# A change to a kernel

A Trainium2 kernel in Tile. Each change is traced through the code before it is run; then its result is given, and at the end why.

## The inputs

From the reference program:

~~~python
D_MODEL = 1024
BATCH = 1
SEQ = 2048
DEPTH = 1
DEC_BATCH = 8
DEC_SEQ = 4
PAST_LEN = 8192
PAGE_SIZE = 128
HEAD_DIM = 64
N_HEADS = 8
ATTN_WIDTH = N_HEADS * HEAD_DIM
POOL_WIDTH = D_MODEL // 2
POOL_WINDOWS = (2, 4, 8, 16)
N_POOL_GROUPS = len(POOL_WINDOWS)
POOL_GROUP = POOL_WIDTH // N_POOL_GROUPS
POOL_HIST = max(POOL_WINDOWS) - 1
D_MIX = ATTN_WIDTH + POOL_WIDTH
PROJ_WIDTH = 3 * ATTN_WIDTH + POOL_WIDTH
DIL_PATTERNS = ((128, 1), (512, 4), (2048, 16))
N_STRIDED = 128
MAX_WINDOW = 2048
Q_BLOCK = 128
D_FF = 2816
CONV_WIDTH = 3
EPS = 1e-6
NEG = -1e30
kernel_name = 'hybrid_dilated_attn_pool_convffn_step'
_drawn_inputs = setup_inputs
def setup_inputs(seed: int = 0) -> dict:
    key = jax.random.key(seed)
    ks = jax.random.split(key, 20)
    f32 = jnp.float32
    wb = min(MAX_WINDOW, PAST_LEN)
    def nrm(k, shape, scale):
        return jax.random.normal(k, shape, f32) * scale
    return {
        'x_prompt': nrm(ks[0], (BATCH, SEQ, D_MODEL), 1.0),
        'x_sample': nrm(ks[1], (DEC_BATCH, DEC_SEQ, D_MODEL), 1.0),
        'cache_k': nrm(ks[2], (DEPTH, DEC_BATCH, wb, N_HEADS, HEAD_DIM), 1.0),
        'cache_v': nrm(ks[3], (DEPTH, DEC_BATCH, wb, N_HEADS, HEAD_DIM), 1.0),
        'state_pool': nrm(ks[4], (DEPTH, DEC_BATCH, POOL_HIST, POOL_WIDTH), 1.0),
        'state_ffn_conv': nrm(ks[5], (DEPTH, DEC_BATCH, CONV_WIDTH - 1, 2 * D_FF), 1.0),
        'g_attn_norm': 1.0 + nrm(ks[6], (DEPTH, D_MODEL), 0.02),
        'w_in': nrm(ks[7], (DEPTH, D_MODEL, PROJ_WIDTH), D_MODEL ** -0.5),
        'g_q': 1.0 + nrm(ks[8], (DEPTH, N_HEADS, HEAD_DIM), 0.02),
        'g_k': 1.0 + nrm(ks[9], (DEPTH, N_HEADS, HEAD_DIM), 0.02),
        'w_pool': nrm(ks[10], (DEPTH, N_POOL_GROUPS, POOL_GROUP, POOL_GROUP), POOL_GROUP ** -0.5),
        'pool_scale': 1.0 + nrm(ks[11], (DEPTH, POOL_WIDTH), 0.02),
        'w_out': nrm(ks[12], (DEPTH, D_MIX, D_MODEL), D_MIX ** -0.5),
        'g_ffn_norm': 1.0 + nrm(ks[13], (DEPTH, D_MODEL), 0.02),
        'w_up': nrm(ks[14], (DEPTH, D_MODEL, 2 * D_FF), D_MODEL ** -0.5),
        'conv_w': nrm(ks[15], (DEPTH, CONV_WIDTH, 2 * D_FF), CONV_WIDTH ** -0.5),
        'conv_b': nrm(ks[16], (DEPTH, 2 * D_FF), 0.02),
        'w_down': nrm(ks[17], (DEPTH, D_FF, D_MODEL), D_FF ** -0.5),
    }
def setup_inputs(seed=0):
    import zlib
    import numpy as np
    out = dict(_drawn_inputs(seed))
    spreads = {}
    factors = {'g_attn_norm': 2.707,
     'g_q': 21.479,
     'g_k': 8.074,
     'pool_scale': 4.819,
     'g_ffn_norm': 7.553,
     'conv_b': 14.396}
    for name, (base, spread) in spreads.items():
        noise = np.random.default_rng([zlib.crc32(name.encode()), seed]).standard_normal(out[name].shape)
        drawn = base * np.exp(spread * noise) if base else spread * noise
        out[name] = __import__('jax').numpy.asarray(drawn.astype(out[name].dtype))
    for name, factor in factors.items():
        out[name] = (out[name] * factor).astype(out[name].dtype)
    return out
~~~

## The kernel

This version passes the check below. Parts that the changes do not touch are left out, as marked.

~~~python
import numpy as np
from contextlib import ExitStack
import concourse.bass as bass
import concourse.tile as tile
from concourse import mybir
from concourse._compat import with_exitstack
from concourse.masks import make_identity
F32 = mybir.dt.float32
F32R = mybir.dt.float32r
AF = mybir.ActivationFunctionType
ALU = mybir.AluOpType
AX = mybir.AxisListType
PSUM = bass.MemoryType.PSUM
DRAM = bass.MemoryType.DRAM
P = 128
S = 2048
DM = 1024
KT = DM // P
H = 8
DH = 64
AW = H * DH
DILS = (1, 4, 16)
SB, SN = 8, 4
NSMP = SB * SN
FF = 2816
NF = FF // P
EPS = 1e-6
BIG = 1e32
CH = 512
NCHUNK = S // CH
OW = 2 * DH + 4
PB = 2 * P
GROUPS = (4, 4, 4, 4, 3, 3)
def f32(ap):
    return ap.bitcast(F32)
@with_exitstack
def kernel_body(ctx, tc, ins, cst, outs):
# ... lines 38 to 51 left out
    cv = cache_v[0].rearrange("b s h d -> b s (h d)")
    const = ctx.enter_context(tc.tile_pool(name="const", bufs=1))
    psum = ctx.enter_context(tc.tile_pool(name="psum", bufs=1, space=PSUM))
    dram = ctx.enter_context(tc.tile_pool(name="dram", bufs=1, space=DRAM))
    ident = const.tile([P, P], F32, name="ident")
    make_identity(nc, ident)
    mhalf = const.tile([P, H], F32, name="mhalf")
    nc.vector.memset(mhalf, -0.5)
    mix_s = const.tile([P, 4, 2 * NSMP], F32R, name="mix_s")
    qT_hi = dram.tile([AW, S], F32, name="qT_hi")
    qT_lo = dram.tile([AW, S], F32, name="qT_lo")
    kT_hi = dram.tile([AW, S], F32, name="kT_hi")
    kT_lo = dram.tile([AW, S], F32, name="kT_lo")
    v_s = dram.tile([S, AW], F32, name="v_s")
    pl_hi = dram.tile([AW, S], F32, name="pl_hi")
    pl_lo = dram.tile([AW, S], F32, name="pl_lo")
    q_smp = dram.tile([NSMP, AW], F32, name="q_smp")
    k_smp = dram.tile([SB, SN - 1 + SN, AW], F32, name="k_smp")
    v_smp = dram.tile([SB, SN - 1 + SN, AW], F32, name="v_smp")
    o_s = [dram.tile([S, 4, OW], F32, name=f"o_s{p}") for p in range(3)]
    h_s = dram.tile([S, DM], F32, name="h_s")
    hn_hi = dram.tile([DM, S], F32, name="hn_hi")
    hn_lo = dram.tile([DM, S], F32, name="hn_lo")
    def rms_scale(pool, sumsq, n, width):
        rows = sumsq.shape[0]
        ms = pool.tile([rows, n], F32, tag=f"ms{n}", name="ms", bufs=2)
        nc.vector.tensor_scalar(out=ms, in0=sumsq, scalar1=1.0 / width, scalar2=EPS, op0=ALU.mult, op1=ALU.add)
        r = pool.tile([rows, n], F32, tag=f"rs{n}", name="rs", bufs=2)
        nc.gpsimd.tensor_tensor(out=r, in0=ms, in1=mhalf[:rows, :n], op=ALU.pow)
        return r
    def norm_rows(pool, xt, g_bc, bufs, tag="xn"):
        rows = xt.shape[0]
        xn = pool.tile([rows, DM], F32, tag=tag, name="xn", bufs=bufs)
        ss = pool.tile([rows, 1], F32, tag="ss", name="ss", bufs=2)
        nc.scalar.activation(xn, xt, AF.Square, accum_out=ss)
        r = rms_scale(pool, ss, 1, DM)
        if g_bc is None:
            nc.scalar.activation(xn, xt, AF.Copy, scale=r)
        else:
            nc.vector.scalar_tensor_tensor(out=xn, in0=xt, scalar=r, in1=g_bc[:rows], op0=ALU.mult, op1=ALU.mult)
        return xn
    def split(hi, lo, src):
        nc.scalar.copy(hi, src)
        nc.vector.tensor_tensor(out=lo, in0=src, in1=f32(hi), op=ALU.subtract)
    def transpose_split(src, hi, lo):
        n = src.shape[0]
        for h in range(2):
            tp = psum.tile([P, 4, P], F32, tag="tp", name="tp", bufs=4)
            for k in range(4):
                kk = 4 * h + k
                nc.tensor.transpose(tp[:, k, :n], src[:, kk * P:(kk + 1) * P], ident[:n, :n])
            split(hi[:, 4 * h:4 * h + 4, :], lo[:, 4 * h:4 * h + 4, :], tp[:, :, :n])
    def sum_halves(ps, out):
        nc.scalar.copy(out, ps[NSMP:2 * NSMP])
        nc.vector.tensor_tensor(out=out, in0=out, in1=ps[:NSMP], op=ALU.add)
        return out
    TERMS = ((0, 0), (0, 1), (1, 0))
    class Later:
        def __init__(self):
            self.n, self.due = 0, []
        def after(self, k, fn):
            self.due.append((self.n + k, fn))
        def burst(self):
            self.n += 1
            while True:
                now = [x for x in self.due if x[0] <= self.n]
                if not now:
                    break
                self.due = [x for x in self.due if x[0] > self.n]
                for _, fn in now:
                    fn()
        def flush(self):
            while self.due:
                self.burst()
    def qk_tile():
        return pq.tile([P, 3, S], F32R, tag="QK", name="QK", bufs=2)
    def load_qk(h, qk, cols):
        rows = slice(h * DH, (h + 1) * DH)
        Q, KH, KL = (qk[:, i, cols] for i in range(3))
        nc.sync.dma_start(f32(Q[0:DH]), qT_hi[rows, cols])
        nc.sync.dma_start(f32(Q[DH:P]), qT_lo[rows, cols])
        for half in range(2):
            hr = slice(half * DH, (half + 1) * DH)
            nc.sync.dma_start(f32(KH[hr]), kT_hi[rows, cols])
            nc.sync.dma_start(f32(KL[hr]), kT_lo[rows, cols])
    def bias_table(h):
        tab = pq.tile([P, 3, 2 * P], F32, tag="tab", name="tab", bufs=2)
        nc.gpsimd.tensor_scalar(out=tab, in0=base, scalar1=2.0 ** -(h + 1), scalar2=None, op0=ALU.mult)
        return tab
    def value_tile(pool, tag):
        t = pool.tile([P, 16, P + 2], F32, tag=tag, name="V", bufs=3 if tag == "V" else 1)
        nc.gpsimd.memset(t[:, :, 0:1], 1.0)
        nc.gpsimd.memset(t[:, :, P + 1:P + 2], 1.0)
        return t
    def load_v(hp, p, t, blocks=slice(0, 16)):
        vs = v_s[:, hp * P:(hp + 1) * P]
        d = t[:, :, 1:P + 1]
        if p == 0:
            nc.sync.dma_start(d[:, blocks], vs.rearrange("(n i) f -> i n f", i=P)[:, blocks])
        elif p == 1:
            for J in range(4):
                nc.sync.dma_start(d[:, 4 * J:4 * J + 4, :], vs[J * CH:(J + 1) * CH].rearrange("(i c) f -> i c f", c=4))
        else:
            nc.sync.dma_start(d, vs.rearrange("(i c) f -> i c f", c=16))
    rows_of = {}
    stv = state_ffn_conv[0].rearrange("b r c -> (b r) c")
    def param_load(j):
        n = 2 * NF if j < 4 else 2 * SB
        row = rows_of[j] = p2.tile([2 * NF, 4 * P], F32, tag="row", name="row", bufs=3)
        if j < 4:
            src = conv_b if j == 3 else conv_w[0, j:j + 1]
            nc.sync.dma_start(row[:, 0:P], src.rearrange("l (c p) -> (l c) p", p=P))
        else:
            nc.sync.dma_start(row[:n], stv[:, (j - 4) * 4 * P:(j - 3) * 4 * P])
    def param_turn(j):
        row = rows_of.pop(j)
        tp = psum.tile([P, 4, P], F32, tag="tp", name="tpc", bufs=4)
        if j < 4:
            n = 2 * NF
            nc.tensor.transpose(tp[:, 0, :n], row[:, 0:P], ident[:n, :n])
            nc.vector.tensor_copy(cw[:, j, :], tp[:, 0, :n])
        else:
            n = 2 * SB
            for c in range(4):
                nc.tensor.transpose(tp[:, c, :n], row[:n, c * P:(c + 1) * P], ident[:n, :n])
            nc.vector.tensor_copy(stT[:, 4 * j - 16:4 * j - 12, 0:n], tp[:, :, :n])
    evac = [0]
    def store_o(p, hp, O, half):
        eng = nc.sync
        dst = o_s[p][:, hp, :]
        s = slice(8 * half, 8 * half + 8)
        if p == 0:
            eng.dma_start(dst.rearrange("(n i) f -> i n f", i=P)[:, s], O[:, s])
        elif p == 1:
            for J in (2 * half, 2 * half + 1):
                eng.dma_start(dst[J * CH:(J + 1) * CH].rearrange("(i c) f -> i c f", c=4),
                                  O[:, 4 * J:4 * J + 4, :])
        else:
            eng.dma_start(dst.rearrange("(i c) f -> i c f", c=16)[:, s], O[:, s])
    def load_head(h):
        qk, tab = qk_tile(), bias_table(h)
        load_qk(h, qk, slice(0, S))
        heads[h] = (*(qk[:, i, :] for i in range(3)), tab)
    pair_v, pair_o, heads = {}, {}, {}
    def next_v(hp, p):
        pair_v[hp, p] = value_tile(p2, "V")
        load_v(hp, p, pair_v[hp, p])
    def views(h, p, idx):
        r = DILS[p]
        blk, c = divmod(idx, r)
        q, kh, kl = (x.rearrange("p (j c) -> p c j", c=r)[:, c, :] for x in heads[h][:3])
        lo = blk - 1 if blk else 0
        return (q[:, blk * P:(blk + 1) * P], kh[:, lo * P:(blk + 1) * P], kl[:, lo * P:(blk + 1) * P],
                ([idx - r] if blk else []) + [idx])
    state = {}
    def scores(it):
        h, p, pr = it
        tab = heads[h][3]
        if pr % 4 == 0:
            state["st"] = pq.tile([P, 8], F32, tag="st", name="st", bufs=4)
        st = state["st"]
        Sp = psum.tile([P, 2, 2 * P], F32, tag="mm", name="Sp", bufs=4)
        Pt = pq.tile([P, 2, 2 * P], F32, tag="P", name="Pt", bufs=4)
        blocks = []
        for s in range(2):
# ... lines 217 to 222 left out
            T = pq.tile([P, 2 * P], F32, tag="T", name="T", bufs=4)
# ... lines 224 to 228 left out
    def turn(it, res):
        st, Pt, blocks = res
        tp = psum.tile([P, 4, P], F32, tag="tp", name="tp2", bufs=4)
        for j, (s, i4, n, b, m) in enumerate(blocks):
            nc.tensor.transpose(tp[:, j, :], Pt[:, s, n * P:(n + 1) * P], ident)
        PT = pq.tile([P, 4, P], F32, tag="PTs", name="PTs", bufs=4)
        if evac[0] % 4:
            nc.vector.tensor_copy(PT[:, :len(blocks)], tp[:, :len(blocks)])
        else:
            nc.scalar.copy(PT[:, :len(blocks)], tp[:, :len(blocks)])
        evac[0] += 1
        return PT
    def values(it, res, PT):
# ... lines 242 to 244 left out
        if h2 == 0 and pr == 0 and h + p:
            pair_o[p] = p2.tile([P, 16, OW], F32, tag="O", name="O", bufs=3)
        O = pair_o[p]
        if pr % 2 == 0:
            state["Op"] = psum.tile([P, 4, DH + 1], F32, tag="tp", name="Op", bufs=4)
# ... lines 250 to 262 left out
    AHEAD = 8
    attn, PTs = {}, {}
    def advance(i):
        if i < len(items):
            attn[i] = scores(items[i])
        if 0 <= i - 2 < len(items):
            PTs[i - 2] = turn(items[i - 2], attn[i - 2])
        if 0 <= i - 3 < len(items):
            values(items[i - 3], attn.pop(i - 3), PTs.pop(i - 3))
    right = ExitStack()
    pw = right.enter_context(tc.tile_pool(name="pw", bufs=1, side="right"))
    with tc.tile_pool(name="p1", bufs=1) as p1:
        W = [(p1 if j == 2 else pw).tile([P, 2, KT, AW], F32R, name=f"W{j}") for j in range(4)]
        g_b = [p1.tile([P, AW], F32, name=f"g_b{j}") for j in range(2)]
        w_pl = p1.tile([P, 2, 4, P], F32R, name="w_pl")
        spT = p1.tile([P, 4, SB * 15], F32, name="spT")
        gcol = p1.tile([P, KT], F32, name="gcol")
        pscale = p1.tile([P, 4], F32, name="pscale")
        icnt = p1.tile([P, 16], F32, name="icnt")
        def load_x(t):
            xt = p1.tile([P if t >= 0 else NSMP, DM], F32, tag="x", name="x", bufs=2)
            nc.sync.dma_start(xt, xp[t * P:(t + 1) * P, :] if t >= 0 else xs)
            return xt
        def rows_to_cols(dst, src, n):
            row = p1.tile([KT, P], F32, tag="t", name="row", bufs=4)
            nc.sync.dma_start(row[:n], src)
            tp = psum.tile([P, 4, P], F32, tag="tp", name="tpr", bufs=4)
            nc.tensor.transpose(tp[:, 0, :n], row[:n], ident[:n, :n])
            nc.vector.tensor_copy(dst, tp[:, 0, :n])
# ... lines 292 to 294 left out
        def load_w(j):
            for k0 in range(0, KT, 2):
                if j == 0 and k0 >= 4:
                    raws = [p1.tile([P, AW], F32, tag="t", name="raw1", bufs=4) for _ in range(2)]
                    for i, r in enumerate(raws):
                        nc.sync.dma_start(r, wv[:, k0 + i, j * AW:(j + 1) * AW])
                else:
                    raw = p1.tile([P, 2, AW], F32, tag="ue", name="raw", bufs=2)
# ... lines 303 to 309 left out
        def norm_gains():
            for j, g in enumerate((g_q, g_k)):
                nc.sync.dma_start(g_b[j], g.rearrange("l h d -> l (h d)").to_broadcast([P, AW]))
            nc.vector.tensor_scalar(out=g_b[0], in0=g_b[0], scalar1=-(DH ** -0.5), scalar2=None, op0=ALU.mult)
        def pool_parameters():
            nc.sync.dma_start(icnt, c_icnt)
            rows_to_cols(pscale, pool_scale.rearrange("l (g p) -> (l g) p", p=P), 4)
            wp = p1.tile([P, 4, P], F32, tag="t", name="wp", bufs=4)
            nc.sync.dma_start(wp, w_pool[0].rearrange("g c d -> c g d"))
            split(w_pl[:, 0], w_pl[:, 1], wp)
            sp = p1.tile([SB * 15, AW], F32, tag="t", name="sp", bufs=4)
            nc.sync.dma_start(sp, state_pool[0].rearrange("b r c -> (b r) c"))
            tp = psum.tile([P, 4, P], F32, tag="tp", name="tps", bufs=4)
# ... lines 323 to 325 left out
            zero = p1.tile([SB, 3, AW], F32, tag="ue", name="zero", bufs=2)
# ... lines 327 to 330 left out
        later = Later()
        def prep(t):
            xt = first[t] if t in first else load_x(t)
            return norm_rows(p1, xt, None, 1)
        def prep_sample(xn):
            xh = p1.tile([P, KT, 2 * NSMP], F32R, tag="xh", name="xhs", bufs=2)
            transpose_split(xn, xh[:, :, :NSMP], xh[:, :, NSMP:])
            return xh
        def prep_t(xn):
            xh = p1.tile([P, 2, KT, P], F32R, tag="xh", name="xh", bufs=2)
            transpose_split(xn, xh[:, 0], xh[:, 1])
            return xh
        def project(t, j, xh):
            ps = psum.tile([P, AW], F32, tag="mm", name="ps", bufs=4)
            if t < 0:
# ... lines 346 to 349 left out
                ps = sum_halves(ps, p1.tile([NSMP, AW], F32, tag="t", name="sm", bufs=4))
# ... lines 351 to 358 left out
        def tp4(src):
            tp = psum.tile([P, 4, P], F32, tag="tp", name="tp", bufs=4)
            n = src.shape[0]
            for k in range(4):
                nc.tensor.transpose(tp[:, k, :n], src[:, k * P:(k + 1) * P], ident[:n, :n])
            return tp
        def finish_v(t, j, ps):
            if t < 0:
                nc.sync.dma_start(nvs, ps)
                nc.sync.dma_start(v_smp[:, 3:, :], ps)
            else:
                v = p1.tile([P, AW], F32, tag="t", name="v", bufs=4)
                nc.scalar.copy(v, ps)
                nc.sync.dma_start(v_s[t * P:(t + 1) * P, :], v)
                nc.sync.dma_start(nv[t * P:(t + 1) * P, :], v)
        def finish_qk(t, j, ps):
            rows = P if t >= 0 else NSMP
            a = p1.tile([rows, AW], F32, tag="t", name="a", bufs=4)
            a3 = a.rearrange("p (h d) -> p h d", d=DH)
            nc.scalar.activation(a, ps, AF.Square)
            ssq = p1.tile([rows, H], F32, tag="ssq", name="ssq", bufs=2)
# ... lines 380 to 394 left out
        def spill_qk(t, j, a):
            tp = tp4(a)
            for i, dst in enumerate(((qT_hi, qT_lo), (kT_hi, kT_lo))[j]):
                s = p1.tile([P, 4, P], F32R, tag="qkh", name="qkh", bufs=3)
                if i == 0:
                    hi = s
                    nc.scalar.copy(hi, tp)
                else:
                    nc.vector.tensor_tensor(out=s, in0=tp, in1=f32(hi), op=ALU.subtract)
                nc.sync.dma_start(dst.rearrange("(a p) t -> p a t", p=P)[:, :, t * P:(t + 1) * P], f32(s))
        def window_sums(cur, g, pick, tag, shape, n):
            sh = 1
            while sh < (2 << g):
                nxt = p1.tile(shape, F32, tag=tag, name="sum", bufs=4)
                lo = 2 * sh - 1
                nc.vector.tensor_tensor(out=pick(nxt, lo, n), in0=pick(cur, lo, n), in1=pick(cur, lo - sh, n - sh),
                                        op=ALU.add)
                cur, sh = nxt, 2 * sh
            return cur
        def mix_group(g, d, n, hi, lo, lag, done=None):
            dh = p1.tile([P, 2, PB], F32R, tag="dh", name="dh", bufs=2)
            split(dh[:, 0, :n], dh[:, 1, :n], d[:, :n])
            later.after(lag, lambda: mix_product(g, dh, n, hi, lo, done))
        def mix_product(g, dh, n, hi, lo, done):
            ps = psum.tile([P, AW], F32, tag="mm", name="pp", bufs=4)
            for i, (a, b) in enumerate(TERMS):
                nc.tensor.matmul(ps[:, :n], w_pl[:, b, g, :], dh[:, a, :n], start=i == 0, stop=i == 2)
            nc.scalar.activation(hi, ps[:, :n], AF.Copy, scale=pscale[:, g:g + 1])
            nc.vector.scalar_tensor_tensor(out=lo, in0=ps[:, :n], scalar=pscale[:, g:g + 1], in1=f32(hi),
                                           op0=ALU.mult, op1=ALU.subtract)
            if done:
                done()
        def finish_u(t, j, ps):
            u = ps
            if t >= 0:
                u = p1.tile([P, AW], F32, tag="t", name="u", bufs=4)
                nc.scalar.copy(u, ps)
            later.after(1, lambda: pool_tile(t, u))
        def pool_tile(t, u):
            tp = tp4(u)
            if t < 0:
                us = p1.tile([P, 4, SB, 19], F32, tag="ue", name="us", bufs=2)
                nc.vector.tensor_copy(us[:, :, :, 0:15], spT.rearrange("p g (b r) -> p g b r", r=15))
                nc.vector.tensor_copy(us[:, :, :, 15:19], tp[:, :, :NSMP].rearrange("p g (b n) -> p g b n", n=SN))
                for g in range(4):
                    cur = window_sums(us[:, g], g, lambda x, a, b: x[:, :, a:b], "cv", [P, SB, 19], 19)
                    d = p1.tile([P, SB, SN], F32, tag="cv", name="ds", bufs=4)
# ... lines 442 to 445 left out
                usc = p1.tile([P, 4, SB * 15], F32, tag="ue", name="usc", bufs=2)
# ... lines 447 to 450 left out
            if s == 0:
                ue = p1.tile([P, 4, 15 + PB], F32, tag="ue", name="ue", bufs=2)
# ... lines 453 to 465 left out
        def pool_group(t, g, ue):
            c0 = (t - 1) * P
            if True:
                cur = window_sums(ue[:, g], g, lambda x, a, b: x[:, a:b], "cv", [P, 15 + PB], 15 + PB)
                d = p1.tile([P, PB], F32, tag="cv", name="d", bufs=4)
                nc.vector.scalar_tensor_tensor(out=d, in0=cur[:, 15:15 + PB], scalar=0.5 ** (g + 1),
# ... lines 472 to 476 left out
                m = p1.tile([P, 2, PB], F32R, tag="mx", name="mx", bufs=2)
                def store():
                    for i, dst in enumerate((pl_hi, pl_lo)):
                        nc.sync.dma_start(dst[g * P:(g + 1) * P, c0:c0 + PB], f32(m[:, i]))
                mix_group(g, d, PB, m[:, 0], m[:, 1], 1, store)
        def store_pool(src, n, dst):
            tp = psum.tile([P, 4, P], F32, tag="tp", name="tpn", bufs=4)
            for g in range(4):
                nc.tensor.transpose(tp[:n, g, :], src[:, g, :], ident)
            o = p1.tile([P, AW], F32, tag="t", name="np", bufs=4)
            nc.vector.tensor_copy(o[:n], tp[:n].rearrange("p g c -> p (g c)"))
            nc.sync.dma_start(dst, o[:n])
        xn = prep(-1)
        load_w(0)
        xh0 = {-1: prep_sample(xn)}
        first[0] = load_x(0)
        norm_gains()
        xn = prep(0)
        for j in range(4):
            project(-1, j, xh0[-1])
            if j == 0:
                xh0[0] = prep_t(xn)
            if j == 2:
                pool_parameters()
            if j < 3:
                load_w(j + 1)
            if j == 3:
                xn = prep(1)
            project(0, j, xh0[0])
        xh = prep_t(xn)
        NT = S // P
        for t in range(1, NT - 2):
            xn = prep(t + 1)
            for j in range(4):
                project(t, j, xh)
                if j == 1:
                    nxt = prep_t(xn)
            xh = nxt
        xn = prep(NT - 1)
        ends = {NT - 2: xh}
        for t, j in ((0, 3), (1, 3), (0, 0), (1, 0), (0, 1), (1, 1)):
            if (t, j) == (1, 3):
                ends[NT - 1] = prep_t(xn)
            project(NT - 2 + t, j, ends[NT - 2 + t])
        right.close()
        right = ctx.enter_context(ExitStack())
        pq = right.enter_context(tc.tile_pool(name="pq", bufs=1, side="right", reuse_waits="tile"))
        base = pq.tile([P, 3, 2 * P], F32, name="base")
# ... lines 525 to 532 left out
        pair_o[0] = pq.tile([P, 16, OW], F32, name="O_first")
        later.flush()
        load_qk(0, qk, slice(3 * CH, S))
        load_v(0, 0, pair_v[0, 0], slice(12, 16))
        for i in range(AHEAD):
            advance(i)
    const2 = ctx.enter_context(tc.tile_pool(name="const2", bufs=1, reuse_waits="tile"))
    cw = const2.tile([P, 4, 2 * NF], F32, name="cw")
    stT = const2.tile([P, 2 * NF, 2 * SB + 2], F32, name="stT")
    TM = CH + NSMP
    ph = ctx.enter_context(tc.tile_pool(name="ph", bufs=1, reuse_waits="tile"))
    def h_tiles():
        return [ph.tile([P, KT, TM], F32R, tag=f"h{i}", name=f"h{i}", bufs=1) for i in range(2)]
    def act_tile(i):
        return (p4 if i % 2 else ph).tile([P, 2, 4, CH], F32R, tag="act", name="act", bufs=1)
    def load_pool(c):
        mB = act_tile(c)
        for i, src in enumerate((pl_hi, pl_lo)):
            nc.sync.dma_start(f32(mB[:, i]), src.rearrange("(g p) t -> p g t", p=P)[:, :, c * CH:(c + 1) * CH])
        return mB
    mBs = {}
    wov = w_out0.rearrange("(k p) f -> p k f", p=P)
    with tc.tile_pool(name="p2", bufs=1, reuse_waits="tile") as p2:
# ... lines 556 to 559 left out
        for i in range(AHEAD, len(items) + 3):
            if i < len(items):
                h, p, pr = items[i]
                if (i == AHEAD or h and p == 0 and pr == 3) and h + 1 < H:
                    load_head(h + 1)
                if h % 2 == 1 and h + 1 < H and p > 0 and pr == 4:
                    next_v((h + 1) // 2, p - 1)
                if h % 2 == 0 and h and p == 0 and pr == 4:
                    next_v(h // 2, 2)
                j, r = divmod(i - 24, 8)
                if r == 0 and 0 <= j < 15:
                    param_load(j)
                if r == 5 and 0 < j < 16:
                    param_turn(j - 1)
                if h == 6 and (8 * p + pr) % 3 == 0:
                    for k in ((8 * p + pr) // 3,):
                        raw = p2.tile([P, CH], F32, tag="row", name="rawo", bufs=3)
                        nc.sync.dma_start(raw, wov[:, k, 0:CH])
                        split(wo0[0][:, k, 0:CH], wo0[1][:, k, 0:CH], raw)
                if (h, p, pr) == (7, 2, 0):
                    mBs[0] = load_pool(0)
            advance(i)
    right.close()
    with tc.tile_pool(name="p4", bufs=1, reuse_waits="tile") as p4:
        later = Later()
        def raw_tile():
            return p4.tile([P, KT, P], F32, tag="raw", name="raw", bufs=3)
        def w_tile():
            return p4.tile([P, 2, KT, P], F32R, tag="w", name="w", bufs=6)
        def sq(name, rows=P, dt=F32):
            return p4.tile([rows, AW], dt, tag="sq", name=name, bufs=8)
        def load_rows(view, k0, half):
            raw = raw_tile().rearrange("p (a k) f -> p a (k f)", a=2)
            n = min(2, view.shape[0] // P - k0)
            nc.sync.dma_start(raw[:, :n], view[k0 * P:(k0 + n) * P, half * CH:(half + 1) * CH]
                              .rearrange("(k p) f -> p k f", p=P))
            w = w_tile().rearrange("p a (b k) f -> p a b (k f)", b=2)
            split(w[:, 0, :n], w[:, 1, :n], raw[:, :n])
            return [w[:, :, i, :] for i in range(n)]
        wo = [[[wo0[b][:, k, 0:CH] for b in range(2)] for k in range(KT)], []]
        def merge_load(t):
            r0 = t * P
            Om = []
            for p in range(3):
                o = p4.tile([P, 4, OW], F32, tag="ex", name="om", bufs=5)
                nc.sync.dma_start(o, o_s[p][r0:r0 + P])
                Om.append(o)
            return Om
        def merge(Om):
            M, E, F, R = (p4.tile([P, 3, 4, 2], F32, tag=t, name=t, bufs=2) for t in ("M", "E", "F", "R"))
            mT = [o[:, :, DH + 1::DH + 2] for o in Om]
            lT = [o[:, :, 0:2 * DH + 3:2 * DH + 2] for o in Om]
            nc.vector.tensor_tensor(out=M[:, 0], in0=mT[0], in1=mT[1], op=ALU.min)
            nc.vector.tensor_tensor(out=M[:, 0], in0=M[:, 0], in1=mT[2], op=ALU.min)
            for p in range(3):
                nc.vector.tensor_tensor(out=E[:, p], in0=mT[p], in1=M[:, 0], op=ALU.subtract)
            nc.scalar.activation(E, E, AF.Exp, scale=-1.0)
            for p in range(3):
                nc.vector.tensor_tensor(out=F[:, p], in0=E[:, p], in1=lT[p], op=ALU.mult)
            nc.vector.tensor_tensor(out=M[:, 0], in0=F[:, 0], in1=F[:, 1], op=ALU.add)
            nc.vector.tensor_tensor(out=M[:, 0], in0=M[:, 0], in1=F[:, 2], op=ALU.add)
            nc.vector.reciprocal(R[:, 0], M[:, 0])
            for p in range(3):
                nc.vector.tensor_tensor(out=E[:, p], in0=E[:, p], in1=R[:, 0], op=ALU.mult)
            at = p4.tile([P, AW], F32, tag="cv", name="at", bufs=4)
            t2 = p4.tile([P, AW], F32, tag="cv", name="t2", bufs=4)
            for p in range(3):
                d = at if p == 0 else t2
                for h2 in range(2):
                    nc.vector.tensor_tensor(
                        out=d.rearrange("p (a b d) -> p a b d", b=2, d=DH)[:, :, h2, :],
                        in0=Om[p][:, :, 1 + h2 * (DH + 1):1 + h2 * (DH + 1) + DH],
                        in1=E[:, p, :, h2, None].to_broadcast([P, 4, DH]), op=ALU.mult)
                if p:
                    nc.vector.tensor_tensor(out=at, in0=at, in1=t2, op=ALU.add)
            return at
        def merge_t(at):
            tp = psum.tile([P, 4, P], F32, tag="tp", name="tpa", bufs=4)
            for k in range(4):
                nc.tensor.transpose(tp[:, k, :], at[:, k * P:(k + 1) * P], ident)
            hi, lo = (sq(n, dt=F32R).rearrange("p (k t) -> p k t", k=4) for n in ("mh", "ml"))
            split(hi, lo, tp)
            return hi, lo
        def load_res(t):
            y = p4.tile([P, DM], F32, tag="ya", name="ya", bufs=5)
            nc.sync.dma_start(y, xp[t * P:(t + 1) * P, :])
            return y
        def out_part(ps, part, t, half):
            c0 = t % 4 * P
            for k in range(4):
                for i, (a, b) in enumerate(TERMS):
                    lhs = mBs[t // 4][:, a, k, c0:c0 + P] if part == 0 else mAs[t][a][:, k, :]
                    nc.tensor.matmul(ps, lhs, wo[half][k + 4 * (1 - part)][b], start=part == 0 and k == 0 and i == 0,
                                     stop=part == 1 and k == 3 and i == 2)
            later.burst()
        def turn_norm(t, xn):
            hn = w_tile()
            transpose_split(xn, hn[:, 0], hn[:, 1])
            for i, dst in enumerate((hn_hi, hn_lo)):
                nc.sync.dma_start(dst.rearrange("(k p) t -> p k t", p=P)[:, :, t * P:(t + 1) * P], f32(hn[:, i]))
        NT = S // P
        res, mAs, ats = {}, {}, {}
        groups = [tuple(range(4))] + [(t, t + 1) for t in range(4, NT, 2)]
        for t in groups[0]:
            ats[t] = merge(merge_load(t))
            for k in range(4 * (t - 1), 4 * t, 2) if t in (1, 2) else ():
                wo[1] += [[w[:, b, :] for b in range(2)] for w in load_rows(w_out0, k, 1)]
            res[t] = load_res(t)
        g_ffn_b = p4.tile([P, DM], F32, name="g_ffn_b")
        nc.sync.dma_start(g_ffn_b, g_ffn_norm.to_broadcast([P, DM]))
        for gi, grp in enumerate(groups):
            c = grp[0] // 4
            if grp[0] % 4 == 0 and c + 1 < NCHUNK:
                mBs[c + 1] = load_pool(c + 1)
            nxt = groups[gi + 1] if gi + 1 < len(groups) else ()
            for half in range(2):
                pss = {}
                for t in grp:
                    pss[t] = psum.tile([P, CH], F32, tag="mm", name="po", bufs=4)
                    out_part(pss[t], 0, t, half)
                for i, t in enumerate(grp):
                    if t in ats:
                        mAs[t] = merge_t(ats.pop(t))
                    out_part(pss[t], 1, t, half)
                    ysl = res[t][:, half * CH:(half + 1) * CH]
                    nc.vector.tensor_tensor(out=ysl, in0=ysl, in1=pss[t], op=ALU.add)
                    if half == (1 if gi == 0 else 0) and i < len(nxt):
                        n = nxt[i]
                        res[n] = load_res(n)
                        ats[n] = merge(merge_load(n))
                        later.after(2, lambda n=n: mAs.update({n: merge_t(ats.pop(n))}) if n in ats else None)
                    if half == 1:
                        y = res.pop(t)
                        nc.sync.dma_start(h_s[t * P:(t + 1) * P, :], y)
                        xn = norm_rows(p4, y, g_ffn_b, 3, tag="raw")
                        later.after(3, lambda t=t, xn=xn: turn_norm(t, xn))
        wuv = w_up0.rearrange("(k p) f -> p k f", p=P)
        ST = p4.tile([P, 3, H, SB, SN], F32, name="ST")
        STf = ST.rearrange("p a h b n -> p a h (b n)")
        attn_s = p4.tile([NSMP, AW], F32, name="attn_s")
        sdist = p4.tile([NSMP, 3, P], F32, name="sdist")
        nc.sync.dma_start(sdist, c_sdist)
        snew = p4.tile([NSMP, H, SN], F32, name="snew")
        nc.sync.dma_start(snew, c_snew)
        wnew = p4.tile([NSMP, SN], F32, name="wnew")
        nc.sync.dma_start(wnew, c_wnew)
        pn = p4.tile([NSMP, H, SN], F32, name="pn")
        rL = p4.tile([NSMP, H], F32, name="rL")
        sel32 = sq("sel32")
        sel = p4.tile([P, 2 * P], F32R, name="sel")
# ... lines 710 to 712 left out
        def heads(ap):
            return ap.rearrange("p (h d) -> p h d", d=DH)
        def cache_rows(c, b, n, p, near):
            if p == 0:
                if n == 0:
                    near[0] = p4.tile([P, AW], F32, tag="near", name="near", bufs=1)
                    nc.sync.dma_start(near[0], c[b, S - P:S, :])
                return near[0]
            t = sq("far")
            src = c[b, S - 4 * P:S, :].rearrange("(i n) f -> n i f", n=4) if p == 1 else \
                c[b].rearrange("(i n) f -> n i f", n=16)
            nc.sync.dma_start(t, src[n])
            return t
        near = [None]
        def sample_scores(b, n):
            q = sq("qb")
            nc.sync.dma_start(q, q_smp[SN * b + n:SN * b + n + 1, :].to_broadcast([P, AW]))
            for p in range(3):
                K = cache_rows(ck, b, n, p, near)
                prod = sq("prod")
                nc.vector.tensor_tensor(out=prod, in0=K, in1=q, op=ALU.mult)
                nc.vector.tensor_reduce(out=ST[:, p, :, b, n], in_=heads(prod), axis=AX.X, op=ALU.add)
        Tn = p4.tile([NSMP, H, SN], F32, name="Tn")
        def sample_new():
            q = sq("qs", NSMP)
            nc.sync.dma_start(q, q_smp)
            for d in range(SN):
                kn = sq("kn", NSMP)
                nc.sync.dma_start(kn, k_smp[:, 3 - d:7 - d, :])
                nc.vector.tensor_tensor(out=kn, in0=kn, in1=q, op=ALU.mult)
                nc.vector.tensor_reduce(out=Tn[:, :, d], in_=heads(kn), axis=AX.X, op=ALU.add)
            nc.vector.tensor_tensor(out=Tn, in0=Tn, in1=snew, op=ALU.add)
        def sample_softmax(h):
            tp = psum.tile([P, 4, P], F32, tag="tp", name="tps", bufs=4)
# ... lines 747 to 749 left out
            nc.vector.scalar_tensor_tensor(out=Tr, in0=sdist, scalar=2.0 ** -(h + 1), in1=tp[:NSMP, 0:3, :],
                                           op0=ALU.mult, op1=ALU.add)
            m = p4.tile([NSMP, 4], F32, tag="sm", name="sm", bufs=2)
            nc.vector.tensor_reduce(out=m[:, 0:1], in_=Tr.rearrange("p a i -> p (a i)"), axis=AX.X, op=ALU.min)
# ... lines 754 to 757 left out
            nc.vector.tensor_tensor(out=pn[:, h, :], in0=pn[:, h, :], in1=wnew, op=ALU.mult)
            nc.vector.tensor_reduce(out=m[:, 3:4], in_=pn[:, h, :], axis=AX.X, op=ALU.add)
            nc.vector.tensor_tensor(out=m[:, 3:4], in0=m[:, 3:4], in1=m[:, 2:3], op=ALU.add)
            nc.vector.reciprocal(rL[:, h:h + 1], m[:, 3:4])
            def back():
                tq = psum.tile([P, 3, NSMP], F32, tag="tp", name="tq", bufs=4)
                for p in range(3):
                    nc.tensor.transpose(tq[:, p, :], Tr[:, p, :], ident[:NSMP, :NSMP])
                nc.vector.tensor_copy(STf[:, :, h, :], tq)
            return back
        def sample_values(b, n):
            tot = None
            for p in range(3):
                V = cache_rows(cv, b, n, p, near)
                prod = sq("pv")
                nc.vector.tensor_tensor(out=heads(prod), in0=heads(V),
                                        in1=ST[:, p, :, b, n, None].to_broadcast([P, H, DH]), op=ALU.mult)
                if tot is None:
                    tot = prod
                else:
                    nc.vector.tensor_tensor(out=tot, in0=tot, in1=prod, op=ALU.add)
            hi, lo = sq("shi", dt=F32R), sq("slo", dt=F32R)
            split(hi, lo, tot)
            def total():
                acc = psum.tile([P, AW], F32, tag="tp", name="sacc", bufs=4)
                lhs = sel[:, P - 1 - (SN * b + n):2 * P - 1 - (SN * b + n)]
                nc.tensor.matmul(acc, lhs, hi, start=True, stop=False)
                nc.tensor.matmul(acc, lhs, lo, start=False, stop=True)
                if b == 0 and n == 0:
                    nc.vector.tensor_copy(attn_s, acc[:NSMP])
                else:
                    nc.vector.tensor_tensor(out=attn_s, in0=attn_s, in1=acc[:NSMP], op=ALU.add)
            return total
        def sample_out():
            a3 = heads(attn_s)
            for d in range(SN):
                vn = sq("vn", NSMP)
                nc.sync.dma_start(vn, v_smp[:, 3 - d:7 - d, :])
                nc.vector.tensor_tensor(out=heads(vn), in0=heads(vn),
                                        in1=pn[:, :, d:d + 1].to_broadcast([NSMP, H, DH]), op=ALU.mult)
                nc.vector.tensor_tensor(out=attn_s, in0=attn_s, in1=vn, op=ALU.add)
            nc.vector.tensor_tensor(out=a3, in0=a3, in1=rL[:, :, None].to_broadcast([NSMP, H, DH]), op=ALU.mult)
        fill = [(3.6, sample_scores, b, n) for b in range(SB) for n in range(SN)]
        fill += [(3.0, sample_new)] + [(1.6, sample_softmax, h) for h in range(H)]
        fill += [(3.7, sample_values, b, n) for b in range(SB) for n in range(SN)] + [(3.0, sample_out)]
        second = []
        credit, kind = [0.0], [None]
        def fill_step(us):
            credit[0] += us
            while second:
                second.pop(0)()
            while fill and credit[0] > 0:
                cost, fn, *args = fill[0]
                if second and fn is not kind[0]:
                    break
                kind[0] = fn
                fill.pop(0)
                credit[0] -= cost
                g = fn(*args)
                if g:
                    second.append(g)
        def load_cols(c0):
            raw = raw_tile()
            nc.sync.dma_start(raw, wuv[:, :, c0:c0 + P])
            w = w_tile()
            split(w[:, 0], w[:, 1], raw)
            return w
        def up_proj(w, hs, spans):
            res = []
            for c0, n in spans:
                ps = psum.tile([P, CH], F32, tag="mm", name="pu", bufs=4)
                i = 0
                for k in range(KT):
                    for a, b in TERMS:
                        nc.tensor.matmul(ps[:, :n], w[:, a, k, :], hs[b][:, k, c0:c0 + n],
                                         start=i == 0, stop=i == 3 * KT - 1)
                        i += 1
                res.append(ps)
            return res
        def add_halves(dst, ps):
            for i in range(2):
                nc.vector.tensor_tensor(out=dst, in0=dst, in1=ps[i * NSMP:(i + 1) * NSMP], op=ALU.add)
        hs_s = p4.tile([P, 2, KT, NSMP], F32R, name="hs_s")
        smp = {}
        def sample_mix():
            y = smp["y"] = p4.tile([NSMP, DM], F32, tag="ya", name="ya", bufs=5)
            nc.sync.dma_start(y, xs)
            mx = smp["mx"] = p4.tile([P, KT, 2 * NSMP], F32R, tag="sq", name="mx", bufs=8)
            tp = psum.tile([P, 4, P], F32, tag="tp", name="tpa", bufs=4)
            for k in range(4):
                nc.tensor.transpose(tp[:, k, :NSMP], attn_s[:, k * P:(k + 1) * P], ident[:NSMP, :NSMP])
            split(mx[:, 0:4, :NSMP], mx[:, 0:4, NSMP:], tp[:, :, :NSMP])
            nc.vector.tensor_copy(mx[:, 4:8], f32(mix_s))
        def sample_proj(half, k0):
            if k0 == 0:
                smp["ps"] = psum.tile([P, CH], F32, tag="tp", name="po", bufs=4)
            ps, mx, y = smp["ps"], smp["mx"], smp["y"]
            w = load_rows(w_out0, k0, half)
            def products():
                for k in (k0, k0 + 1):
                    for b in range(2):
                        nc.tensor.matmul(ps[:2 * NSMP], mx[:, k, :], w[k - k0][:, b, :], start=k + b == 0,
                                         stop=k + b == KT)
                if k0 == KT - 2:
                    add_halves(y[:, half * CH:(half + 1) * CH], ps)
            return products
        def sample_norm():
            xn = norm_rows(p4, smp["y"], g_ffn_b, 3, tag="raw")
            return lambda: transpose_split(xn, hs_s[:, 0], hs_s[:, 1])
        fill += [(2.5, sample_mix)] + [(2.3, sample_proj, h, k) for h in range(2) for k in range(0, KT, 2)]
        fill += [(3.0, sample_norm)]
        def store_ffn_state():
            nfo = new_ffn[0, 0]
            nfs = new_ffn_s[0].rearrange("b r c -> (b r) c")
            for j in range(11):
                tp = psum.tile([P, 4, P], F32, tag="tp", name="tpf", bufs=4)
                for k in range(4):
                    nc.tensor.transpose(tp[:18, k, :], stT[:, 4 * j + k, :], ident)
                o = p4.tile([18, 4 * P], F32, tag="cv", name="nfo", bufs=4)
                nc.vector.tensor_copy(o, tp[:18])
                nc.sync.dma_start(nfs[:, j * 4 * P:(j + 1) * 4 * P], o[0:16])
                nc.sync.dma_start(nfo[:, j * 4 * P:(j + 1) * 4 * P], o[16:18])
        for c in range(NCHUNK):
            last = c == NCHUNK - 1
            T = TM if last else CH
            spans = [(0, T // 2), (T // 2, T // 2)] if last else [(0, CH)]
            nt = 5 if last else 4
            def spread(pss, prompt, sample):
                if not last:
                    return [(prompt, pss[0])]
                h = T // 2
                return [(prompt[:, 0:h], pss[0][:, :h]), (prompt[:, h:CH], pss[1][:, :CH - h]),
                        (sample, pss[1][:, CH - h:h].rearrange("p (b n) -> p b n", n=SN))]
            first = {ct: load_cols(ct * P) for ct in (0, NF)}
            hs = h_tiles()
            for i, src in enumerate((hn_hi, hn_lo)):
                for k in range(0, KT, 4):
                    nc.sync.dma_start(f32(hs[i][:, k:k + 4, 0:CH]), src.rearrange("(k p) t -> p k t", p=P)
                                      [:, k:k + 4, c * CH:(c + 1) * CH])
            ya = []
            def load_h():
                for tau in range(4):
                    y = p4.tile([P, DM], F32, tag="ya", name="ya", bufs=5)
                    nc.sync.dma_start(y, h_s[c * CH + tau * P:c * CH + (tau + 1) * P, :])
                    ya.append(y)
                if last:
                    ya.append(smp["y"])
# ... lines 905 to 909 left out
            def conv_tile(ct):
# ... lines 911 to 913 left out
                ex = p4.tile([P, 2 + CH], F32, tag="ex", name="ex", bufs=5)
                nc.vector.tensor_copy(ex[:, 0:2], stT[:, ct, 16:18])
                es = None
                if last:
                    es = p4.tile([P, SB, 6], F32, tag="es", name="es", bufs=2)
                    nc.vector.tensor_copy(es[:, :, 0:2], stT[:, ct, 0:16].rearrange("p (b r) -> p b r", r=2))
                o = p4.tile([P, TM], F32, tag="cv", name="cv", bufs=4)
# ... lines 921 to 935 left out
            def up_pair(i, slot, act):
                gt = conv_tile(i)
                vt = conv_tile(NF + i)
                sg = p4.tile([P, TM], F32, tag="cv", name="sg", bufs=4)
                nc.scalar.activation(sg[:, :T], gt[:, :T], AF.Silu)
                nc.vector.tensor_tensor(out=vt[:, :T], in0=vt[:, :T], in1=sg[:, :T], op=ALU.mult)
                split(act[0][:, 0, slot, :], act[0][:, 1, slot, :], vt[:, :CH])
                if last:
                    split(act[1][:, slot, :NSMP], act[1][:, slot, NSMP:], vt[:, CH:T])
            def down(i0, n, act):
                fin = i0 + n == NF
                for half in range(2):
# ... lines 948 to 950 left out
                    for tau in range(nt):
                        ps = psum.tile([P, CH], F32, tag="tp", name="pd", bufs=4)
# ... lines 953 to 972 left out
            for n in GROUPS:
                act = (act_tile(n_act),
                       p4.tile([P, 4, 2 * NSMP], F32R, tag="acs", name="acs", bufs=2) if last else None)
# ... lines 976 to 987 left out
def _constants():
# ... lines 989 to 994 left out
    n = np.tile(np.arange(SN), SB)[:, None]
# ... lines 996 to 1004 left out
_INS = ['x_prompt', 'x_sample', 'cache_k', 'cache_v', 'state_pool', 'state_ffn_conv', 'g_attn_norm', 'w_in', 'g_q',
        'g_k', 'w_pool', 'pool_scale', 'w_out', 'g_ffn_norm', 'w_up', 'conv_w', 'conv_b', 'w_down']
_OUTS = [(1, S, DM), (SB, SN, DM), (1, 1, S, H, DH), (1, 1, S, H, DH), (1, 1, 15, AW), (1, 1, 2, 2 * FF),
         (1, SB, SN, H, DH), (1, SB, SN, H, DH), (1, SB, 15, AW), (1, SB, 2, 2 * FF)]
def kernel(**inputs):
# ... lines 1010 to 1013 left out
    for name in _INS:
        a = np.ascontiguousarray(inputs[name])
        arrays[f"in_{name}_dram"] = a
        ins.append(nc.dram_tensor(f"in_{name}_dram", a.shape, mybir.dt.from_np(a.dtype), kind="ExternalInput").ap())
    for i, a in enumerate(_constants()):
        arrays[f"const_{i}_dram"] = a
        cst.append(nc.dram_tensor(f"const_{i}_dram", a.shape, F32, kind="ExternalInput").ap())
    for i, shape in enumerate(_OUTS):
        outs.append(nc.dram_tensor(f"out_{i}_dram", shape, F32, kind="ExternalOutput").ap())
# ... lines 1023 to 1027 left out
~~~

## The check

Each version is built for the chip and then run in the instruction-level simulator with its race detector on. The run must end, and the outputs must be finite and agree with the reference within bounds. A version can fail by a data race, a semaphore race, a deadlock, NaN or inf, wrong values, a read of memory that it has not written, or a refusal by the build. The simulator fills memory that was never written with NaN and refuses most reads of bytes that still belong to an earlier tile. Tile gives a tile its slot at its first write; tiles of one tag take their slots in the order in which the code first writes them, while other ready work may be reordered; a deadlock over slots is found when the kernel is built. The race detector takes semaphore waits and drains, with what follows from them, as order. Queue order serves between TensorE's matmuls and transposes, except in the row-tile case below; on another engine it does not order a compute instruction's write after an earlier compute instruction's read, whatever the distance. It also counts as data races, when nothing orders them, two engines on one PSUM bank and 32-partition quadrant, reads included; two matmuls from different row tiles of one tiling mode into one bank and quadrant; and two Pool instructions in which different Q7 cores both read or both write the same 16 partitions, the cores being counted from each operand's start partition. A wait on an engine's compute instruction covers its earlier compute instructions. Most reads of SBUF or PSUM bytes last written under another tensor's name are refused, padding included.

## Change 1, to the kernel above

~~~diff
--- before.py
+++ after.py
@@ -672,27 +672,32 @@
             if grp[0] % 4 == 0 and c + 1 < NCHUNK:
                 mBs[c + 1] = load_pool(c + 1)
             nxt = groups[gi + 1] if gi + 1 < len(groups) else ()
-            for half in range(2):
-                pss = {}
-                for t in grp:
-                    pss[t] = psum.tile([P, CH], F32, tag="mm", name="po", bufs=4)
-                    out_part(pss[t], 0, t, half)
-                for i, t in enumerate(grp):
-                    if t in ats:
-                        mAs[t] = merge_t(ats.pop(t))
-                    out_part(pss[t], 1, t, half)
-                    ysl = res[t][:, half * CH:(half + 1) * CH]
-                    nc.vector.tensor_tensor(out=ysl, in0=ysl, in1=pss[t], op=ALU.add)
-                    if half == (1 if gi == 0 else 0) and i < len(nxt):
-                        n = nxt[i]
-                        res[n] = load_res(n)
-                        ats[n] = merge(merge_load(n))
-                        later.after(2, lambda n=n: mAs.update({n: merge_t(ats.pop(n))}) if n in ats else None)
-                    if half == 1:
-                        y = res.pop(t)
-                        nc.sync.dma_start(h_s[t * P:(t + 1) * P, :], y)
-                        xn = norm_rows(p4, y, g_ffn_b, 3, tag="raw")
-                        later.after(3, lambda t=t, xn=xn: turn_norm(t, xn))
+            pss = {}
+            def first_part(t, half):
+                pss[t, half] = psum.tile([P, CH], F32, tag="mm", name="po", bufs=4)
+                out_part(pss[t, half], 0, t, half)
+            def second_part(t, half):
+                ps = pss.pop((t, half))
+                out_part(ps, 1, t, half)
+                ysl = res[t][:, half * CH:(half + 1) * CH]
+                nc.vector.tensor_tensor(out=ysl, in0=ysl, in1=ps, op=ALU.add)
+            for t in grp:
+                first_part(t, 0)
+            for i, t in enumerate(grp):
+                if t in ats:
+                    mAs[t] = merge_t(ats.pop(t))
+                second_part(t, 0)
+                if i < len(nxt):
+                    n = nxt[i]
+                    res[n] = load_res(n)
+                    ats[n] = merge(merge_load(n))
+                    later.after(2, lambda n=n: mAs.update({n: merge_t(ats.pop(n))}) if n in ats else None)
+                first_part(t, 1)
+                second_part(t, 1)
+                y = res.pop(t)
+                nc.sync.dma_start(h_s[t * P:(t + 1) * P, :], y)
+                xn = norm_rows(p4, y, g_ffn_b, 3, tag="raw")
+                later.after(3, lambda t=t, xn=xn: turn_norm(t, xn))
         wuv = w_up0.rearrange("(k p) f -> p k f", p=P)
         ST = p4.tile([P, 3, H, SB, SN], F32, name="ST")
         STf = ST.rearrange("p a h b n -> p a h (b n)")
~~~

### Trace

1. The diff has one hunk, inside `for gi, grp in enumerate(groups)`.
 - `for half in range(2)` goes. `pss` is keyed by `(t, half)` and its tiles keep tag "mm" (4 PSUM slots).
 - `first_part` and `second_part` hold the old part-0 and part-1 calls and the add into `res[t]` (tag "ya", 5 slots).
 - Half 0 of part 0 is issued for the whole group. Then, per tile, come `merge_t`, second half-0 part, load and merge for the next group, both half-1 parts, store and norm.
 - The guard `half == (1 if gi == 0 else 0)` is gone, so for gi = 0 the next merges move earlier. This touches tags "ex" (5), "cv" (4), "sq" (8), "tp" (4) and the burst count of `later`.

2. PSUM "mm". In group 0, `first_part(0..3, 0)` takes all four banks. `first_part(0,1)` needs a fifth tile.
 - Can it get a slot? The release of `pss[0,0]` needs the second-part matmuls and the VectorE add, both written before `first_part(0,1)`. It takes that bank.
 - `pss[0,1]` is freed by its own add before i = 1. The trip i = 1 does the same after `pss[1,0]`. At i = 3 only one tile is live.
 - A two-tile group uses at most two live banks plus those awaiting release. No cycle on this tag by itself.

3. Accumulation groups. `start=part == 0 and k == 0 and i == 0` runs first in each tile's own bank, and `stop=part == 1 ...` last. The tile `[P, CH]` fp32 is 2 KiB, one full bank, so no other group's start clears its written-bits. The skill's PSUM page says a first matmul's flag clears only that bank's bits, so interleaving across banks leaves sums intact.

4. "ya". `res[0..3]` occupy four slots. At i = 0 `load_res(4)` takes the fifth. Then `y = res.pop(0)` is stored and normed. At i = 1 `load_res(5)` takes the slot of `res[0]`, whose accesses are all written before. In later groups, two residents and two loads fit in five. `y` is stored after both halves' adds, so its contents are complete.

5. Burst count in group 0. `later` starts at n = 0, and each `out_part` ends in `later.burst()`.
 - Four half-0 first parts: n = 4.
 - i = 0: `merge_t(ats.pop(0))`, then `second_part(0,0)`: n = 5.
 - `ats[4] = merge(merge_load(4))`, and `later.after(2, ...)` is due at 7.
 - `first_part(0,1)`: n = 6. `second_part(0,1)`: its `out_part` brings n = 7, so the lambda runs there, and 4 is in `ats`. `merge_t(at4)` is written at this point.
 - Only at i = 1 does `merge_t(ats.pop(1))` follow.
 Before the change, the first such lambda came in half 1, after `ats` 0 to 3 had all been turned.

6. "cv", four slots. Each `merge` writes `at` and then `t2`, both tag "cv". `t2` dies at the last `at += t2`; `at` lives until the transposes in `merge_t`.
 - The prelude writes at0, t2_0, at1, t2_1, at2, t2_2, at3, t2_3.
 - at0 to at3 eventually hold all four slots, so t2_3 must wait for one. Does that already block? It waits for the transposes of at0. Those need at0, complete long ago, and a "tp" slot whose earlier users are finished. In code order at0's `tp` is the first "tp" tile of this phase. TensorE can do the four first parts and then at0's transposes, without tile 3. It resolves: t2_3 gets at0's slot.
 - Now merge(4), written at i = 0. t2_3 dies after at3 completes, and at4 takes its slot. Live are at1, at2, at3, at4, which is all four. t2_4 has no slot until at1, at2 or at3 is transposed.

7. Can at1's transposes run first? They are written in `merge_t(at1)` at i = 1, into `tp = psum.tile([P, 4, P], F32, tag="tp", name="tpa", bufs=4)`.
 - By step 5 `merge_t(at4)` is written before that, with its own "tp" tile. Tiles of one tag are first written in code order, so at1's `tp` may not be written before at4's `tp`. Free banks in "tp" do not alter that order.
 - at4's `tp` is first written by a transpose reading at4. That read follows `nc.vector.tensor_tensor(out=at, in0=at, in1=t2, op=ALU.add)`, which needs t2_4.
 - The same order holds for at2 and at3, turned still later.
 The loop: t2_4 waits for a "cv" slot; the slot waits for at1 (or at2, at3) to be transposed; that waits for the first write of at4's `tp`; that waits for at4's sum; that waits for t2_4.

8. Could a "cv" slot come free in another way? Nothing between the prelude and i = 1 in this phase pops another `at`. `norm_rows` here uses tag "raw", and `merge` keeps E, F, M and R under their own tags. No other tile release helps. `if n in ats` does not skip the call, since 4 was just stored. Reordering ready work does not help, because t2_4's write is not ready and the tag order binds the rest.

9. Remaining places. "sq": mAs[0] has had its last read when `merge_t(at4)` is written, so at most a few pairs are live in eight slots. "ex": three `Om` tiles per merge in five slots, each consumed within its merge, so the next load waits only on earlier reads. In later groups `ats` holds no untransposed backlog beyond the next pair. at and t2 for two tiles then fit in four slots, so the trouble is confined to group 0.

10. Weighing. PSUM accumulation, "ya" and "mm" hold. The cycle over "cv" and "tp" in group 0 depends on counts and code order alone, not on timing, so it is met on every schedule. It would be found while slots are assigned, before any run could show wrong values. Forecast: deadlock found at the build.

Verdict before the run: it deadlocks (chance of passing: 5 in 100).

### Result

The version deadlocked.

~~~text
DeadlockException: Deadlock detected!
Tile act_9282 (needed by I-9283, InstDMACopy from kernel.py::551) is waiting for a slot of tag 'act' (without tag= or offset=, a tile's tag is its name) of pool 'ph' (bufs=1); all of that tag's slots are held by act_8104.
Tile es_20061 (needed by I-20062, InstTensorCopy from kernel.py::924) is waiting for a slot of tag 'es' (without tag= or offset=, a tile's tag is its name) of pool 'p4' (bufs=2); all of that tag's slots are held by es_19907, es_19974.
Tile po_9156 (needed by I-9157, InstMatmult from kernel.py::652) is waiting for a slot of tag 'mm' of pool 'psum' (bufs=4); all of that tag's slots are held by po_8872, po_8885, po_8898, po_9073.
Tile act_9781 (needed by I-9782, InstDMACopy from kernel.py::551) is waiting for a slot of tag 'act' (without tag= or offset=, a tile's tag is its name) of pool 'p4' (bufs=1); all of that tag's slots are held by act_8856.
Tile t2_8961 (needed by I-8964, InstTensorTensor from kernel.py::629) is waiting for a slot of tag 'cv' of pool 'p4' (bufs=4); all of that tag's slots are held by at_8748, at_8795, at_8842, at_8960.
Tile ya_9341 (needed by I-9342, InstDMACopy from kernel.py::645) is waiting for a slot of tag 'ya' (without tag= or offset=, a tile's tag is its name) of pool 'p4' (bufs=5); all of that tag's slots are held by ya_8768, ya_8815, ya_8852, ya_8933, ya_9036.
Tile om_9343 (needed by I-9344, InstDMACopy from kernel.py::605) is waiting for a slot of tag 'ex' of pool 'p4' (bufs=5); all of that tag's slots are held by om_8937, om_8939, om_9038, om_9040, om_9042.
Tile near_11121 (needed by I-11122, InstDMACopy from kernel.py::724) is waiting for a slot of tag 'near' (without tag= or offset=, a tile's tag is its name) of pool 'p4' (bufs=1); all of that tag's slots are held by near_10799.
If the tiles on a line above must be live at the same time, raise bufs= for their tag or give some of them another tag.
  line 1028, in kernel: with tile.TileContext(nc) as tc:
~~~

## Trying a fix

Steps 6 and 7 found it: `t2_8961` is t2_4; `at_8748`, `at_8795`, `at_8842` and `at_8960` are at1, at2, at3 and at4. The repair tried here starts group 0's merges for tiles 4 and 5 after enough old `at` tiles have been turned.

~~~diff
--- before.py
+++ after.py
@@ -688,6 +688,7 @@
                     mAs[t] = merge_t(ats.pop(t))
                 second_part(t, 0)
-                if i < len(nxt):
-                    n = nxt[i]
+                j = i + len(nxt) - len(grp)
+                if j >= 0:
+                    n = nxt[j]
                     res[n] = load_res(n)
                     ats[n] = merge(merge_load(n))
~~~

Tile 4 now merges at i = 2, with only at3 waiting: at3, at4 and t2_4 need three of four "cv" slots. Tile 5 merges at i = 3, and its `merge_t` falls due after two bursts, inside the last `second_part`. Later groups keep j = i, and the last never merges. The `turn_norm` calls interleave differently with `merge_t`, but their rows are complete; "ya", "raw" and "w" stay within bounds. A fault in left-out lines is the remaining risk. Chance of passing: 91 in 100.

The patched version passed the check.

The pass confirms that postponing group 0's two merges, from i = 0 and 1 to i = 2 and 3, cures the deadlock and that no second fault was hidden behind it; the patched version was not run on a chip. The per-tile order that the change set up stays. What is given up is the earlier start of those merges in group 0. Later groups are unchanged, and no other printed place needs mending.

## Why change 1 failed

The rule that decides is stated with the check: tiles of one tag are first written in the order of the code. A callback that is written early can therefore put its tile ahead of the one whose use would free a slot. In the passing kernel, tile 4 was merged only in half 1, when half 0 had transposed all four old `at` tiles, so its `at` and `t2` found room.

On a chip. The build stops while the instructions are being ordered, so no program exists and nothing reaches a chip.

The trace in hindsight. The forecast was right, by the right cause. Steps 5 to 7 decided it: the lambda due at 7, the four `at` tiles in "cv", and the "tp" order. The message confirms the waiting `t2` and its holders, and so settles step 6's doubt whether the prelude itself blocks: `at_8960` had its slot, so it did not. Step 2 holds too: "mm" is held by the half-0 tiles of 1, 2 and 3 and by `po_9073`, which by its place is `first_part(1, 1)`, so tile 0's half-1 bank had been freed. What step 9 says of "sq" and of the later groups agrees with the pass of the patched version. The "tp" link is not named in the message; it rests on the printed code and the stated order rule.

To carry over. When a change moves a prefetch that allocates from a shared tag earlier, count the tiles still unconsumed at that point plus the prefetch's own temporaries against `bufs`. Then run the deferred-callback counter by hand to see whether the prefetched tile's consumer is written ahead of the consumers that would free the slots.
